# Token-mixing layer and squared-ReLU MLP with residuals, split-precision matmuls

A Trainium2 kernel in raw Bass, and a series of changes to it. Each change is traced through the code, then its result is given.

The kernel runs a token-mixing layer and then an MLP, each with a residual, over 512 tokens of width 1024. A weight product is three matmuls on high and low parts: the scalar engine writes the high parts, the vector engine the low parts, and the tensor engine accumulates in eight PSUM banks. The MLP works in four quarters of an UP and a DOWN pass with seven block products each; the sync queue loads weight blocks into ten slots, and block sums are made by Pool's accumulating DMAs or by the vector engine. At the end `weigh` multiplies the sums in `by_token` by a weight row, and `finish` scales them and adds the residual that was kept in DRAM and reloaded into `back`. Every engine has its own instruction stream, and counting semaphores order all accesses.

## The inputs

The reference program's inputs, by name, type and shape:

~~~text
x: float32 [1, 512, 1024]
norm_mix_pre: float32 [1, 1024]
norm_mix_post: float32 [1, 1024]
norm_ffn_pre: float32 [1, 1024]
norm_ffn_post: float32 [1, 1024]
w_in: float32 [1, 1024, 10240]
conv_a_w: float32 [1, 3, 1024]
conf_dw_w: float32 [1, 31, 1024]
conf_dw_b: float32 [1, 1024]
conf_ln_g: float32 [1, 1024]
conf_ln_b: float32 [1, 1024]
sgu_ln_g: float32 [1, 1024]
sgu_ln_b: float32 [1, 1024]
sgu_ws: float32 [1, 8, 128, 128]
sgu_b: float32 [1, 8, 128]
w_branch: float32 [1, 3, 1024, 1024]
w_out: float32 [1, 1024, 1024]
w_ff1: float32 [1, 1024, 4096]
w_ff2: float32 [1, 4096, 1024]
~~~

## The kernel

This version passes the check below. Parts that the changes do not touch are left out, as marked.

~~~python
from contextlib import ExitStack
import concourse.bass as bass
from concourse import mybir
F32 = mybir.dt.float32
F32R = mybir.dt.float32r
ALU = mybir.AluOpType
ACT = mybir.ActivationFunctionType
P = 128
D = 1024
SEQ = 512
KT = D // P
CH = SEQ // P
HALF = D // 2
CONV_A = 3
CONF_K = 31
PAD = CONF_K - 1
QUARTERS = 4
EPS = 1e-6
ROOT_D = 32
assert ROOT_D ** 2 == D
RING = 4
RAW = 2
WARM, WARM_AGAIN = 20, 6
V_BLOCKS = ((0, 0), (0, 1), (0, 2), (1, 0), (1, 1), (1, 2), (0, 3), (1, 3), (2, 0), (2, 1), (2, 2), (2, 3),
            (3, 0), (3, 1), (3, 2), (3, 3))
V_TURNS = {(0, 1): 1, (1, 2): 2, (2, 1): 3}
COL_A = 0
COL_CONF = COL_A + CONV_A
COL_CONF_B = COL_CONF + CONF_K
COL_LN_G = COL_CONF_B + 1
COL_LN_B = COL_LN_G + 1
COL_SGU_G = COL_LN_B + 1
COL_SGU_B = COL_SGU_G + 1
COLS = COL_SGU_B + 1
ROW_MIX_PRE, ROW_MIX_POST, ROW_FFN_PRE, ROW_FFN_POST = range(4)
U_V = 0
U_MIX = U_V + 2 * CH
PER_TILE = 6
U_GATE = U_MIX + PER_TILE * KT
U_OUT = U_GATE + 3 * 2 * KT
U_FF = U_OUT + KT
HALF_T = SEQ // 2
UP, DOWN = 0, 1
ORDER = ((1, 2, 5, 3, 6, 7, 4), (5, 1, 2, 3, 6, 7, 4))
PER_BLOCK = 2 * len(ORDER[UP])
PER_QUARTER = 2 * PER_BLOCK
UNITS = U_FF + QUARTERS * PER_QUARTER
BLOCK_UNITS = KT
SET_OF = {1: "11", 2: "12", 4: "22", 5: "22-21", 3: "21+12-11-22", 6: "21-22-11", 7: "11-21"}
X_DONE = {"11": 4, "12": 4, "22": 7, "22-21": 8, "21+12-11-22": 9, "21-22-11": 10, "11-21": 11}
H_ORDER = ("22", "22-21", "11", "12", "21+12-11-22", "21-22-11", "11-21")
H_SLOT = {"22": 4, "22-21": 0, "11-21": 0, "11": 1, "21-22-11": 1, "12": 2, "21+12-11-22": 3}
LOADED = {1: (0, 0), 2: (1, 0), 3: (1, 1), 5: (0, 0)}
ADDED = {5: (0, 1), 6: (1, 1), 4: (1, 0), 7: (0, 1)}
SLOTS = 10
def slot_of(f, product):
    return {1: 0, 2: 2, 3: 6, 7: 6}.get(product, 8 if f == DOWN else 4)
def ff_unit(q, f, product, h):
    return U_FF + q * PER_QUARTER + f * PER_BLOCK + 2 * ORDER[f].index(product) + h
def piece_of(u):
    q, n = divmod(u - U_FF, PER_QUARTER)
    f, n = divmod(n, PER_BLOCK)
    return q, f, ORDER[f][n // 2], n % 2
def stands_alone(u):
    return piece_of(u)[:3] == (QUARTERS - 1, DOWN, 7)
def is_loaded(u):
    return piece_of(u)[2] in LOADED or stands_alone(u)
def by_dma(u):
    return piece_of(u)[2] in (5, 6, 4) or stands_alone(u)
def ff_slot(u):
    _, f, product, h = piece_of(u)
    return (4 if stands_alone(u) else slot_of(f, product)) + h
def earlier_in_slot(u):
    return [v for v in range(U_FF, u) if ff_slot(v) == ff_slot(u)]
def ff_loads(u):
    many = sum(is_loaded(v) for v in earlier_in_slot(u))
    return 16 * (U_FF // RAW + 2 * many + 1 if ff_slot(u) < RAW else many + 1)
def side_loads(q, f):
    return 16 * (U_FF // RAW + 2 * (2 * q + f) + 2)
def sums_beside(q, f, h):
    return 2 * (2 * q + f) + h + 1
def sums_in_slot(u):
    return 16 * (sum(by_dma(v) for v in earlier_in_slot(u)) + 1)
def source(u, added=False):
    q, f, product, h = piece_of(u)
    k_half, n_half = (ADDED if added else LOADED)[3 if not added and stands_alone(u) else product]
    if f == DOWN:
        k_half = 1 - k_half
    at = 2 * (2 * k_half + n_half) if f == UP else CH * n_half + 2 * k_half
    return U_FF + (2 * q + f) * BLOCK_UNITS + at + h
def up_bank(q, product):
    return 4 if product == 2 else 2 * (q % 2) if product in (1, 6, 7, 4) else 2 - 2 * (q % 2)
def down_bank(q, product):
    return 6 if product == 2 else up_bank(q, product)
ON_TOP_OF = {6: 1, 7: 6, 4: 7, 3: 5}
ADDS = {1: (1, 0, 1), 2: (1, 0, 1), 5: (0, 1, -1), 3: (1, 1, -1), 6: (1, 1, -1), 7: (0, 1, -1), 4: (0, 0, 1)}
FIRST_SUMS = tuple((0, product) for product in (5, 1, 3, 4))
def is_read(q, product):
    return product != 2 or q == QUARTERS - 1
def sums_after(q, product, t):
    earlier = sum(2 * is_read(p, n) for p in range(q) for n in ORDER[DOWN])
    for n in ORDER[DOWN]:
        if n == product:
            return earlier + t + 1
        earlier += 2 * is_read(q, n)
SOURCE = {"22": "22", "11": "11", "12": "12", "22-21": "22", "11-21": "21", "21-22-11": "11",
          "21+12-11-22": "12"}
FINAL = (2, 3, 0, 1)
SQUARES = ((2, 0), (3, 0), (2, 1), (3, 1), (0, 1), (1, 1), (0, 0), (1, 0))
LAST_PRODUCT = {(1, 0): 2, (1, 1): 6, (0, 1): 7, (0, 0): 4}
TAPS_OWN = (4, 4, 3, 4)
TAPS_NEXT = (3, 3)
N_OWN, N_NEXT = sum(TAPS_OWN), sum(TAPS_NEXT)
N_LATE = CONF_K - 1 - N_OWN - N_NEXT
BLOCKS = ((0, 0), (1, 0), (2, 0), (0, 1), (1, 1), (2, 1), (3, 0), (3, 1))
BLOCK_PIECES = ([(n, piece) for n in range(2) for piece in range(CH - 1)] +
                [(n, CH - 1) for n in range(2)] +
                [(n, piece) for n in range(2, len(BLOCKS)) for piece in range(CH)])
class Count:
    def __init__(self, first, i=None, per=0):
        self.first, self.i, self.per = first, i, per
    def plus(self, n):
        return Count(self.first + n, self.i, self.per)
    def times(self, n, more=0):
        here = n * self.first + more
        return here if self.i is None else self.i * (n * self.per) + here
    @property
    def ring(self):
        return self.first % RING
    @property
    def raw(self):
        return self.first % RAW
    def loads(self):
        here = 16 * (self.first // RAW + 1)
        return here if self.i is None else self.i * (16 * self.per // RAW) + here
def build(nc, x_d, units_d, cols_d, rows_d, ws_d, bs_d, out_d):
    kept_d = nc.dram_tensor("mixed_kept", (SEQ, D), F32, kind="Internal").ap()
    with ExitStack() as ctx:
        place = {}
        def sb(name, shape, dt=F32):
            place[name] = -(-nc.sbuf_base // 32) * 32
            return ctx.enter_context(nc.sbuf_tensor(name, shape, dt))
        def over(name, shape, first, skip=0, dt=F32):
            return nc.alloc_sbuf_tensor_at(name, shape, dt, offset=place[first] + 4 * skip)
        def sem(name):
            return ctx.enter_context(nc.semaphore(name))
# ... lines 147 to 188 left out
        ps = ctx.enter_context(nc.psum_tensor("ps", [P, 8, 512], F32))
# ... lines 190 to 193 left out
        def set_over(name, first, skip=0, many=4):
            return over(name, [P, many, CH, HALF_T], first, skip * D, dt=F32R)
# ... lines 196 to 207 left out
        def plain(name, first, skip=0):
            return over(name, [P, CH, HALF_T], first, skip * D)
# ... lines 210 to 290 left out
        rectified = sem("rectified")
        hidden = sem("hidden")
        hidden_diff = sem("hidden_diff")
        set_hi_ready = sem("set_hi_ready")
        set_lo_ready = sem("set_lo_ready")
        tile_done = sem("tile_done")
        mlp_sum = sem("mlp_sum")
        out_weighted = sem("out_weighted")
        end_root = sem("end_root")
        end_rstd = sem("end_rstd")
        out_ready = sem("out_ready")
        out_stored = sem("out_stored")
        def block_whole(engine, c, half, before, first_unit):
            if c < CH - 1:
                engine.wait_ge(block_done, before + BLOCKS.index((c, half)) + 1)
            else:
                engine.wait_ge(unit_done, first_unit + CH * (half + 1))
        block = ctx.enter_context(nc.Block())
        @block.sync
        def _(sp):
            def load(unit, slot):
                sp.dma_start(raw[:, slot, :], units_d[unit]).then_inc(raw_loaded[slot], 16)
            def x_load(c):
                sp.dma_start(resid[:, c, :], x_d[c * P:(c + 1) * P, :]).then_inc(x_loaded[c], 16)
            x_load(0)
            sp.dma_start(row[0], rows_d[ROW_MIX_PRE:ROW_MIX_PRE + 1, :].to_broadcast([P, D])
                         ).then_inc(rows_loaded, 16)
            for slot in range(RAW):
                load(slot, slot)
            x_load(1)
            for slot in range(RAW):
                sp.wait_ge(w_lo_ready, slot + 1)
                load(RAW + slot, slot)
                x_load(2 + slot)
            sp.dma_start(cols[:, :, :], cols_d).then_inc(cols_loaded, 16)
            with sp.Fori(2, U_FF // RAW) as i:
                for slot in range(RAW):
                    sp.wait_ge(w_lo_ready, i * RAW + (slot - RAW + 1))
                    load(i * RAW + slot, slot)
            def ff_load(q, f, product):
                for h in range(2):
                    u = ff_unit(q, f, product, h)
                    slot = ff_slot(u)
                    if earlier_in_slot(u) and slot < RAW:
                        sp.wait_ge(summed, sums_beside(q, f, h) - 2)
                    elif earlier_in_slot(u):
                        sp.wait_ge(w_lo_ready, earlier_in_slot(u)[-1] + 1)
                    elif slot < 2:
                        sp.wait_ge(w_lo_ready, u - RAW + 1)
                    elif slot < 4:
                        sp.wait_ge(spatial_done, KT)
                        sp.wait_ge(a_step, 3 * KT)
                        sp.wait_ge(s_step, 3 * KT)
                    elif slot < 6:
                        sp.wait_ge(y_c_lo, KT)
                    elif slot < 8:
                        sp.wait_ge(mixed_in, 4 * CH)
                    else:
                        sp.wait_ge(mixed_kept[CH - 2 + h], 16)
                        sp.wait_ge(sumsq_ready, 4 * CH)
                    sp.dma_start(slots[slot], units_d[source(u)]).then_inc(raw_loaded[slot], 16)
            def side_load(q, f):
                for h in range(2):
                    sp.wait_ge(w_lo_ready, ff_unit(q, f, 1, h) + 1)
                    sp.dma_start(slots[h], units_d[source(ff_unit(q, f, 7, h), added=True)]
                                 ).then_inc(raw_loaded[h], 16)
            ff_load(0, UP, 1)
            ff_load(0, UP, 2)
            ff_load(0, UP, 5)
            for c in range(CH):
                if c == CH - 1:
                    ff_load(0, UP, 3)
                sp.wait_ge(mixed_in, 4 * c + 4)
                sp.dma_start(kept_d[c * P:(c + 1) * P, :], resid[:, c, :]).then_inc(mixed_kept[c], 16)
            side_load(0, UP)
            def behind_sums(q, f, product):
                u = ff_unit(q, f, product, 1)
                sp.wait_ge(raw_added[ff_slot(u)], sums_in_slot(u))
            for q in range(QUARTERS):
                if q == 1:
                    behind_sums(0, DOWN, 6)
                if q:
                    for product in (5, 1, 2, 3):
                        if (q, product) == (1, 2):
                            behind_sums(0, DOWN, 4)
                        ff_load(q, UP, product)
                    side_load(q, UP)
                for product in (5, 1, 2, 3):
                    if q == 0 and product == 5:
                        behind_sums(0, UP, 6)
                    elif q == 0 and product == 1:
                        behind_sums(0, DOWN, 5)
                    ff_load(q, DOWN, product)
                if q < QUARTERS - 1:
                    side_load(q, DOWN)
                else:
                    ff_load(q, DOWN, 7)
            sp.wait_ge(unit_done, ff_unit(QUARTERS - 1, UP, 4, 1) + 1)
            for c in range(CH):
                sp.wait_ge(mixed_kept[c], 16)
            sp.dma_start(end_row, rows_d[ROW_FFN_POST:ROW_FFN_POST + 1, :].to_broadcast([P, D])
                         ).then_inc(end_row_loaded, 16)
            sp.dma_start(back[:, :, :], kept_d.rearrange("(c p) n -> p c n", p=P)).then_inc(back_loaded, 16)
            for n, c in enumerate(FINAL):
                for half in range(2):
                    sp.wait_ge(out_ready, 2 * n + half + 1)
                    w = slice(half * HALF, (half + 1) * HALF)
                    sp.dma_start(out_d[c * P:(c + 1) * P, w], by_token[:, c, w]).then_inc(out_stored, 16)
            sp.wait_ge(out_stored, 16 * 2 * CH)
        @block.gpsimd
        def _(pool):
            nc.gpsimd.memset(power[:, :], -0.5).then_inc(consts_ready, 1)
            nc.gpsimd.memset(ident[:, :], 0.0).then_inc(consts_ready, 1)
            nc.gpsimd.memset(mean_of[:, :], 1.0 / D).then_inc(consts_ready, 1)
            nc.gpsimd.memset(ones[:, :].bitcast(F32), 1.0).then_inc(consts_ready, 1)
            pool.wait_ge(consts_ready, 4)
            nc.gpsimd.affine_select(out=ident[:, :], in_=ident[:, :], compare_op=ALU.not_equal,
                                    fill=1.0, base=0, pattern=[[-1, P]],
                                    channel_multiplier=1).then_inc(consts_ready, 1)
            steps = 0
            def inverse_rms(n, column, second=None):
                nonlocal steps
                pool.wait_ge(sumsq_ready, max(column, second or 0) + 1)
                other = 0.0 if second is None else sumsq[:, second:second + 1]
                nc.gpsimd.tensor_scalar(meansq[:, n:n + 1], sumsq[:, column:column + 1], other, EPS,
                                        ALU.add, ALU.add).then_inc(meansq_step, 1)
                steps += 1
                pool.wait_ge(meansq_step, steps)
                nc.gpsimd.tensor_tensor(rstd[:, n:n + 1], meansq[:, n:n + 1], power[:, 0:1],
                                        ALU.pow).then_inc(rstd_ready, 1)
            for c in range(CH):
                inverse_rms(c, c)
            def load_spatial(j, slot):
                pool.dma_start(ws_raw[:, slot, :], ws_d[j]).then_inc(spatial_loaded[slot], 16)
                pool.dma_start(bs_row[:, slot, :],
                               bs_d[j:j + 1, :].to_broadcast([P, P])).then_inc(spatial_loaded[slot], 16)
            def mask_spatial(slot, loads):
                pool.wait_ge(spatial_loaded[slot], loads)
                nc.gpsimd.affine_select(out=ws_raw[:, slot, :], in_=ws_raw[:, slot, :],
                                        compare_op=ALU.is_ge, fill=0.0, base=0, pattern=[[1, P]],
                                        channel_multiplier=-1).then_inc(ws_masked, 1)
            for j in range(2):
                load_spatial(j, j)
            pool.wait_ge(bn_ready, 3 * CH)
            nc.gpsimd.tensor_scalar(v_rstd[:, 0, :], mv[:, :, 1], 1.0, EPS, ALU.mult,
                                    ALU.add).then_inc(v_rstd_ready, 1)
            pool.wait_ge(v_rstd_ready, 1)
            nc.gpsimd.tensor_tensor(v_rstd[:, 1, :], v_rstd[:, 0, :], power[:, :],
                                    ALU.pow).then_inc(v_rstd_ready, 1)
            for j in range(KT):
                if j >= 2:
                    pool.wait_ge(s_step, 3 * (j - 1))
                    load_spatial(j, j % 2)
                mask_spatial(j % 2, 32 * (j // 2 + 1))
            for j in range(KT):
                pool.wait_ge(conf_tap, KT * (N_OWN + N_NEXT) + N_LATE * (j + 1))
                if j == 0:
                    pool.wait_ge(s_step, 3 * KT)
                    nc.gpsimd.tensor_copy(u_act[:, :], conf[:, j, :]).then_inc(chan_sum, 1)
                else:
                    pool.wait_ge(chan_sum, j)
                    nc.gpsimd.tensor_tensor(u_act[:, :], u_act[:, :], conf[:, j, :],
                                            ALU.add).then_inc(chan_sum, 1)
            for j in range(1, KT):
                pool.wait_ge(squared, j + 1)
                if j > 1:
                    pool.wait_ge(sq_sum, j - 1)
                nc.gpsimd.tensor_tensor(nrm[:, 0, :], nrm[:, 0, :], nrm[:, j, :],
                                        ALU.add).then_inc(sq_sum, 1)
            def add_block(q, f, product, halves=(0, 1)):
                for h in halves:
                    u = ff_unit(q, f, product, h)
                    slot = ff_slot(u)
                    if is_loaded(u):
                        pool.wait_ge(raw_loaded[slot], ff_loads(u))
                    else:
                        pool.wait_ge(w_lo_ready, earlier_in_slot(u)[-1] + 1)
                    pool.dma_start(slots[slot], units_d[source(u, added=True)],
                                   accum_op=ALU.add).then_inc(raw_added[slot], 16)
            for c in range(CH):
                if c == CH - 1:
# ... lines 472 to 479 left out
                    for h in range(2):
                        add_block(0, UP, 4, (h,))
                        add_block(0, DOWN, 5, (h,))
                if q == QUARTERS - 1:
                    add_block(q, DOWN, 7)
                add_block(q, DOWN, 6)
                if q < QUARTERS - 1:
                    add_block(q + 1, UP, 5)
                add_block(q, DOWN, 4)
                if q < QUARTERS - 1:
                    add_block(q + 1, DOWN, 5)
            for n, c in enumerate(FINAL):
                first = min(SQUARES.index((c, half)) for half in range(2))
                pool.wait_ge(sumsq_ready, 4 * CH + first + 1)
                nc.gpsimd.tensor_scalar(meansq[:, 3 * CH + n:3 * CH + n + 1],
                                        sumsq[:, 4 * CH + first:4 * CH + first + 1], EPS, 0.0,
                                        ALU.add, ALU.add).then_inc(meansq_step, 1)
        @block.scalar
        def _(act):
            def copy_hi(dst, src, scale=1.0):
                return nc.scalar.activation(dst, src, ACT.Copy, scale=scale)
            def split_hi(u, into=None, free=True):
                act.wait_ge(raw_loaded[u.raw], u.loads())
                if free and u.first >= RING:
                    act.wait_ge(unit_done, u.times(1, 1 - RING))
                copy_hi(w_hi[:, u.ring, :] if into is None else into,
                        raw[:, u.raw, :]).then_inc(w_hi_ready, 1)
# ... lines 507 to 518 left out
            def after(u):
                act.wait_ge(unit_done, u.times(1, 1))
            def sum_squares(n, src, dump):
                nc.scalar.activation(dump, src, ACT.Square, scale=1 / ROOT_D,
                                     accum_out=sumsq[:, n:n + 1]).then_inc(sumsq_ready, 1)
            def turned_hi(n, c, dst, banks):
                for g in range(2):
                    act.wait_ge(turned, 2 * n + g + 1)
                    copy_hi(dst[:, 4 * g:4 * g + 4, c * P:(c + 1) * P],
                            ps[:, banks + g, :].rearrange("p (k t) -> p k t", k=4)
                            ).then_inc(act_hi_ready, 1)
# ... lines 530 to 552 left out
            def mix_tile(u, j, b):
                tile = j.times(1)
                after(u)
                if j.first:
                    act.wait_ge(glu_ready, j.times(1))
                nc.scalar.activation(th, ps[:, 0, :], ACT.Tanh, scale=0.5).then_inc(th_ready, 1)
                split_hi(u.plus(RING))
                after(u.plus(1))
# ... lines 561 to 570 left out
                nc.scalar.activation(v_tile[:, :, :], by_token[:, :, bass.ds(j.times(P), P)],
                                     ACT.Copy).then_inc(v_tile_ready, 1)
                after(u.plus(2))
                if j.first:
                    act.wait_ge(prod_ready, j.times(1))
                nc.scalar.activation(h_copy, ps[:, 2, :], ACT.Copy).then_inc(h_copied, 1)
                split_hi(u.plus(2 + RING))
                after(u.plus(3))
# ... lines 579 to 582 left out
                nc.scalar.activation(y_a[:, :], prod[:, 0:SEQ], ACT.Copy,
                                     scale=cols[:, tile, COL_A:COL_A + 1]).then_inc(a_tap0, 1)
                after(u.plus(4))
                split_hi(u.plus(4 + RING))
# ... lines 587 to 601 left out
            def gate(u, n, b):
                after(u)
                if n.first >= 2:
                    act.wait_ge(gated, n.times(1, -1))
                nc.scalar.activation(duo[:, b, :], ps[:, 2 * b, :], ACT.Tanh,
                                     scale=0.5).then_inc(gate_ready, 1)
                split_hi(u.plus(RING))
            def behind_branch(u):
                after(u.plus(1))
                split_hi(u.plus(1 + RING))
# ... lines 612 to 656 left out
            def first_ff(units):
                for n in units:
                    act.wait_ge(unit_done, U_OUT + n + 1)
                    ff_hi(U_FF + n, free=False)
            def part(c):
                return slice(c % 2 * P, (c % 2 + 1) * P)
# ... lines 663 to 683 left out
            def x_difference_hi(name, done):
                act.wait_ge(x_diff, done)
                copy_hi(xs_hi[name], x_of[name][:, :, :]).then_inc(x_hi_ready, 1)
# ... lines 687 to 702 left out
            def done(q, f, product, h):
                act.wait_ge(unit_done, ff_unit(q, f, product, h) + 1)
            def split_behind(q, f, product, h):
                u = ff_unit(q, f, product, h) + RING
                if u < UNITS:
                    ff_hi(u)
            def keep(q, product, name, h=None):
# ... lines 710 to 713 left out
                else:
                    dst = h_of[name][:, 2 * h:2 * h + 2, :]
                    src = ps[:, bank + h, :].rearrange("p (e t) -> p e t", e=2)
                nc.scalar.activation(dst, src, ACT.Copy).then_inc(kept, 1)
            def rectify(q, n, name, sign):
                h = h_of[name][:, :, :]
                nc.scalar.activation(h, h, ACT.Relu, scale=sign).then_inc(rectified, 1)
                act.wait_ge(rectified, 4 * q + n)
                nc.scalar.activation(h, h, ACT.Square).then_inc(hidden, 1)
            def set_hi(q, name):
                copy_hi(hs_hi[name], h_of[SOURCE[name]][:, :, :]).then_inc(set_hi_ready, 1)
            for q in range(QUARTERS):
                done(q, UP, 1, 0)
                if q:
                    act.wait_ge(set_lo_ready, len(H_ORDER) * q)
                keep(q, 1, "22", 0)
                split_behind(q, UP, 1, 0)
# ... lines 731 to 790 left out
                set_hi(q, "12")
                for product in ORDER[DOWN]:
                    for h in range(2):
                        if ff_unit(q, DOWN, product, h) + RING < UNITS:
                            done(q, DOWN, product, 1)
                            split_behind(q, DOWN, product, h)
                    if product == 5:
                        act.wait_ge(hidden_diff, 4 * q + 4)
                        set_hi(q, "21+12-11-22")
                    elif product == 1:
                        set_hi(q, "21-22-11")
                        set_hi(q, "11-21")
                    for n, (c, half) in enumerate(SQUARES):
                        if q < QUARTERS - 1 or LAST_PRODUCT[c // 2, half] != product:
                            continue
                        act.wait_ge(mlp_sum, sums_after(q, product, c % 2))
                        if n >= 2:
                            act.wait_ge(sumsq_ready, 4 * CH + n - 1)
                        sum_squares(4 * CH + n, by_token[:, c, half * HALF:(half + 1) * HALF],
                                    ps[:, 4 + n % 2, :])
                        if (c, 1 - half) in SQUARES[:n]:
                            last = 3 * CH + FINAL.index(c)
                            act.wait_ge(sumsq_ready, 4 * CH + n + 1)
                            act.wait_ge(meansq_step, last + 1)
                            nc.scalar.activation(rstd[:, last:last + 1], sumsq[:, 4 * CH + n:4 * CH + n + 1],
                                                 ACT.Sqrt, bias=meansq[:, last:last + 1]).then_inc(end_root, 1)
        @block.vector
        def _(dve):
            def lo(dst, src, hi, scale=None):
                if scale is None:
                    return nc.vector.tensor_tensor(dst, src, hi, ALU.subtract)
                return nc.vector.scalar_tensor_tensor(out=dst, in0=src, scalar=scale, in1=hi,
                                                      op0=ALU.mult, op1=ALU.subtract)
            def split_lo(u, into=None, hi=None):
                dve.wait_ge(w_hi_ready, u.times(1, 1))
                lo(w_lo[:, u.ring, :] if into is None else into, raw[:, u.raw, :],
                   w_hi[:, u.ring, :] if hi is None else hi).then_inc(w_lo_ready, 1)
            def ff_lo(u, into=None, hi=None):
                dve.wait_ge(w_hi_ready, u + 1)
                lo(w_lo[:, u % RING, :] if into is None else into, slots[ff_slot(u)],
                   w_hi[:, u % RING, :] if hi is None else hi).then_inc(w_lo_ready, 1)
            def after(u):
                dve.wait_ge(unit_done, u.times(1, 1))
            def turned_lo(n, c, hi, dst, banks):
                for g in range(2):
                    dve.wait_ge(act_hi_ready, 2 * n + g + 1)
                    lo(dst[:, 4 * g:4 * g + 4, c * P:(c + 1) * P],
                       ps[:, banks + g, :].rearrange("p (k t) -> p k t", k=4),
                       hi[:, 4 * g:4 * g + 4, c * P:(c + 1) * P]).then_inc(act_lo_ready, 1)
# ... lines 840 to 854 left out
            def statistics(half):
                for c in range(CH):
                    dve.wait_ge(v_ready, half * CH + c + 1)
                    nc.vector.bn_stats(bn[:, c, half, :],
                                       by_token[:, c, half * HALF:(half + 1) * HALF]).then_inc(bn_ready, 1)
            for n in range(2 * CH):
                u = Count(U_V + n)
# ... lines 862 to 876 left out
            def conf_taps(tile, first, many, before):
                for n in range(many):
# ... lines 879 to 881 left out
                    nc.vector.scalar_tensor_tensor(
                        out=conf[:, tile, :], in0=glu[:, tile, k:k + SEQ],
                        scalar=cols[:, tile, COL_CONF + k:COL_CONF + k + 1], in1=conf[:, tile, :],
                        op0=ALU.mult, op1=ALU.add).then_inc(conf_tap, 1)
            def mix_tile(u, j, b, first):
                tile = j.times(1)
                own = 0
                late = 0
                def taps_own(step):
                    nonlocal own
                    done = own
                    own += TAPS_OWN[step]
                    conf_taps(tile, 1 + done, TAPS_OWN[step],
                              lambda n: j.times(N_OWN + N_NEXT, done + n))
# ... lines 896 to 1034 left out
            def part(c):
                return slice(c % 2 * P, (c % 2 + 1) * P)
            def x_lo(name, done, at=slice(0, HALF_T)):
                dve.wait_ge(x_hi_ready, done)
                lo(xs_lo[name][:, :, at], x_of[name][:, :, at], xs_hi[name][:, :, at]).then_inc(x_lo_ready, 1)
            def x_turned(c):
# ... lines 1041 to 1046 left out
                dve.wait_ge(x_hi_ready, 2 * c + 1)
                dve.wait_ge(mixed_kept[0], 16)
                dve.wait_ge(sumsq_ready, CH + 3)
                nc.vector.tensor_tensor(x_of["22-21"][:, :, part(c)], src, x_of["21"][:, :, part(c)],
                                        ALU.subtract).then_inc(x_diff, 1)
# ... lines 1052 to 1055 left out
            for c in range(CH):
                if c == CH - 1:
                    x_turned(c - 1)
                for half in range(2):
                    w = slice(half * HALF, (half + 1) * HALF)
                    dve.wait_ge(sumsq_ready, CH + 3 * c + half + 1)
                    nc.vector.tensor_tensor(by_token[:, c, w], ps[:, 2 * c + half, :], row[0][:, w],
                                            ALU.mult).then_inc(mixed_in, 1)
                dve.wait_ge(rstd_ready, CH + 2 * c + 1)
                dve.wait_ge(mixed_in, 4 * c + 2)
                nc.vector.scalar_tensor_tensor(out=resid[:, c, :], in0=by_token[:, c, :],
                                               scalar=rstd[:, CH + 2 * c:CH + 2 * c + 1],
                                               in1=resid[:, c, :], op0=ALU.mult,
                                               op1=ALU.add).then_inc(mixed_in, 1)
                dve.wait_ge(mixed_in, 4 * c + 3)
                nc.vector.tensor_tensor(by_token[:, c, :], resid[:, c, :], row[1],
# ... lines 1072 to 1083 left out
            def minus(dst, first, second):
                return nc.vector.scalar_tensor_tensor(out=dst[:, :, :], in0=first[:, :, :], scalar=-1.0,
                                                      in1=second[:, :, :], op0=ALU.mult, op1=ALU.subtract)
            def done(q, f, product, h):
                dve.wait_ge(unit_done, ff_unit(q, f, product, h) + 1)
            def split_behind(q, f, product, h):
                u = ff_unit(q, f, product, h) + RING
                if u < UNITS:
                    ff_lo(u)
            def sum_beside(q, f, h):
                slot = slots[slot_of(f, 7) + h]
                dve.wait_ge(raw_loaded[h], side_loads(q, f))
                dve.wait_ge(w_lo_ready, ff_unit(q, f, 3, h) + 1)
                nc.vector.tensor_tensor(slot, slot, slots[h], ALU.add).then_inc(summed, 1)
            def join(q, product, name, h=None):
                bank = up_bank(q, product)
                if h is None:
                    at, src = h_of[name][:, :, :], ps[:, bank:bank + 2, :].rearrange("p b (e t) -> p (b e) t", e=2)
                else:
                    at = h_of[name][:, 2 * h:2 * h + 2, :]
                    src = ps[:, bank + h, :].rearrange("p (e t) -> p e t", e=2)
                nc.vector.tensor_tensor(at, src, at, ALU.add).then_inc(joined, 1)
            def set_lo(q, name):
                dve.wait_ge(set_hi_ready, len(H_ORDER) * q + H_ORDER.index(name) + 1)
                lo(hs_lo[name], h_of[SOURCE[name]][:, :, :], hs_hi[name]).then_inc(set_lo_ready, 1)
            def difference(q, n, first, second):
                nc.vector.tensor_tensor(h_of[first if n == 1 else second][:, :, :], h_of[first][:, :, :],
                                        h_of[second][:, :, :], ALU.subtract).then_inc(hidden_diff, 1)
            def half_of(n_half):
                return slice(n_half * HALF, (n_half + 1) * HALF)
            def add_product(q, product, t):
                m_half, n_half, sign = ADDS[product]
                if sums_after(q, product, t) > 2:
                    dve.wait_ge(mlp_sum, sums_after(q, product, t) - 2)
                y = by_token[:, 2 * m_half + t, half_of(n_half)]
                src = ps[:, down_bank(q, product) + t, :]
                if (q, product) in FIRST_SUMS:
                    nc.vector.tensor_scalar(y, src, float(sign), None, ALU.mult).then_inc(mlp_sum, 1)
                else:
                    nc.vector.tensor_tensor(y, y, src, ALU.add if sign > 0 else ALU.subtract
                                            ).then_inc(mlp_sum, 1)
            def weigh(c, half):
                nc.vector.tensor_tensor(last_weighted[c][:, half_of(half)], by_token[:, c, half_of(half)],
                                        end_row[:, half_of(half)], ALU.mult).then_inc(out_weighted, 1)
            def finish(n, halves=(0, 1)):
                c = FINAL[n]
                scale = rstd[:, 3 * CH + n:3 * CH + n + 1]
                if 0 in halves:
                    dve.wait_ge(end_root, n + 1)
                    nc.vector.reciprocal(scale, scale).then_inc(end_rstd, 1)
                    dve.wait_ge(end_rstd, n + 1)
                for half in halves:
                    nc.vector.scalar_tensor_tensor(out=by_token[:, c, half_of(half)],
                                                   in0=last_weighted[c][:, half_of(half)],
                                                   scalar=scale,
                                                   in1=back[:, c, half_of(half)], op0=ALU.mult,
                                                   op1=ALU.add).then_inc(out_ready, 1)
            for q in range(QUARTERS):
                done(q, UP, 1, 0)
                split_behind(q, UP, 1, 0)
                done(q, UP, 1, 1)
                split_behind(q, UP, 1, 1)
                if q == 0:
# ... lines 1147 to 1157 left out
                if q == 0:
                    split_behind(q, UP, 2, 1)
                dve.wait_ge(kept, 5 * q + 2)
                join(q, 2, "22")
                if q:
# ... lines 1163 to 1182 left out
                if q:
                    done(q, UP, 3, 1)
                    split_behind(q, UP, 3, 1)
                    dve.wait_ge(kept, 5 * q + 5)
                    done(q, UP, 6, 0)
                    join(q, 6, "21", 0)
# ... lines 1189 to 1191 left out
                else:
                    dve.wait_ge(kept, 5)
                    done(q, UP, 6, 0)
                    join(q, 6, "21", 0)
# ... lines 1196 to 1201 left out
                done(q, UP, 7, 0)
                dve.wait_ge(kept, 5 * q + 4)
                join(q, 7, "11", 0)
                dve.wait_ge(hidden, 4 * q + 2)
                dve.wait_ge(set_lo_ready, len(H_ORDER) * q + 1)
                difference(q, 1, "22", "21")
                split_behind(q, UP, 7, 0)
# ... lines 1209 to 1220 left out
                dve.wait_ge(hidden_diff, 4 * q + 2)
                dve.wait_ge(set_lo_ready, len(H_ORDER) * q + 3)
                minus(h_of["11"], h_of["22"], h_of["11"]).then_inc(hidden_diff, 1)
                set_lo(q, "12")
                dve.wait_ge(hidden_diff, 4 * q + 3)
                dve.wait_ge(set_lo_ready, len(H_ORDER) * q + 4)
                minus(h_of["12"], h_of["11"], h_of["12"]).then_inc(hidden_diff, 1)
                if q == 0:
                    dve.wait_ge(turned, 4 * CH)
                for n, product in enumerate(ORDER[DOWN]):
                    dve.wait_ge(tile_done, len(ORDER[DOWN]) * q + n + 1)
                    if is_read(q, product) and product != 5:
                        add_product(q, product, 0)
                    if product == 3 and q < QUARTERS - 1:
                        sum_beside(q, DOWN, 1)
                    last_set = {1: "21+12-11-22", 2: "21-22-11", 3: "11-21"}.get(product)
                    if last_set:
                        set_lo(q, last_set)
                    if product == 2 and q < QUARTERS - 1:
                        sum_beside(q, DOWN, 0)
                    if q == QUARTERS - 1 and product == 6:
                        for c in (2, 3):
                            weigh(c, 0)
                    if q == QUARTERS - 1 and product == 7:
                        dve.wait_ge(out_weighted, 4)
                        finish(0)
                    if q == QUARTERS - 1 and product == 4:
                        dve.wait_ge(mlp_sum, sums_after(q, product, 0))
                        weigh(0, 0)
                        weigh(0, 1)
                    done(q, DOWN, product, 1)
                    if is_read(q, product) and product != 5:
                        add_product(q, product, 1)
                    for h in range(2):
                        if q == QUARTERS - 1 and product == 6:
                            dve.wait_ge(mlp_sum, sums_after(q, product, 1))
                            weigh(2 + h, 1)
                        split_behind(q, DOWN, product, h)
                    if product == 5:
                        for t in range(2):
                            add_product(q, product, t)
                    if q < QUARTERS - 1:
                        continue
                    if product == 2:
                        dve.wait_ge(end_row_loaded, 16)
                        dve.wait_ge(back_loaded, 16)
                    elif product == 7:
                        finish(1)
                    elif product == 4:
                        weigh(1, 1)
                        dve.wait_ge(mlp_sum, sums_after(q, product, 1))
                        weigh(1, 0)
            dve.wait_ge(out_weighted, 6)
            finish(2)
            dve.wait_ge(out_weighted, 8)
            finish(3)
        @block.tensor
        def _(pe):
            def products(bank, left_hi, left_lo, right_hi, right_lo, first, final, on_top=False):
                nc.tensor.matmul(ps[:, bank, :], left_hi, right_hi, start=first, stop=False,
                                 skip_group_check=on_top)
                nc.tensor.matmul(ps[:, bank, :], left_hi, right_lo, start=False, stop=False,
                                 skip_group_check=on_top)
                return nc.tensor.matmul(ps[:, bank, :], left_lo, right_hi, start=False, stop=final,
                                        skip_group_check=on_top)
            def ready(u):
                pe.wait_ge(w_lo_ready, u.times(1, 1))
# ... lines 1288 to 1303 left out
            def token_unit(u, piece, half, hi, low):
                ready(u)
                for c in range(CH):
                    mm = token_block(c, piece, hi, low, w_hi[:, u.ring, :], w_lo[:, u.ring, :],
                                     half * CH + c)
                mm.then_inc(unit_done, 1)
# ... lines 1310 to 1333 left out
            def s_v_block(c, n):
                u = Count(U_V + n)
                return token_block(c, n, a_hi, a_lo, w_hi[:, u.ring, :], w_lo[:, u.ring, :], c)
            def keep_warm(many):
                for _ in range(many):
                    nc.tensor.matmul(ps[:, 7, :], ones[:, :], ones[:, :].unsqueeze(1).to_broadcast([P, CH, P]),
                                     start=True, stop=True)
# ... lines 1341 to 1367 left out
            def pair(u, hi, low, b, whole=None):
                channel_unit(u, a_hi, a_lo, 2 * b)
                if whole is not None:
                    pe.wait_ge(whole, KT)
                channel_unit(u.plus(1), hi, low, 2 * b + 1)
# ... lines 1373 to 1392 left out
            def turn_between(n, piece):
                for c in range(CH - 1):
                    if (n, piece) == (BLOCKS.index((c, 1)) + 2, 1):
                        turn(CH + c, c, 2 * c)
            resident_products(U_OUT, c_hi, c_lo, a_hi, a_lo,
                              lambda piece: pe.wait_ge(merged_lo, 2 * piece + 2), turn_between)
            def on(product):
                return product in ON_TOP_OF
# ... lines 1401 to 1463 left out
SILU_TILES = {5: (0,), 6: (1, 2, 3), 7: (4, 5, 6, 7)}
def resident(buffer, n):
    return buffer[:, 2 * n:2 * n + 2, :].rearrange("p k t -> p (k t)")
def kernel(x, norm_mix_pre, norm_mix_post, norm_ffn_pre, norm_ffn_post, w_in, conv_a_w, conf_dw_w,
# ... lines 1468 to 1472 left out
    def channel_units(w):
        return w.reshape(KT, P, -1, P).transpose(2, 1, 0, 3).reshape(-1, P, D)
    def token_units(w):
        return w.reshape(CH, 2, P, 2, HALF).transpose(3, 0, 2, 1, 4).reshape(-1, P, D)
# ... lines 1477 to 1479 left out
    def interleave(*parts):
        return np.stack([channel_units(p) for p in parts], axis=1).reshape(-1, P, D)
# ... lines 1482 to 1499 left out
    ins = [nc.dram_tensor(name, a.shape, F32, kind="ExternalInput").ap() for name, a in arrays.items()]
    out = nc.dram_tensor("y_out", (SEQ, D), F32, kind="ExternalOutput").ap()
# ... lines 1502 to 1505 left out
~~~

## The check

Each version is built for the chip and then run in the instruction-level simulator with its race detector on. The run must end, and the outputs must be finite and agree with the reference within bounds. A version can fail by a data race (a PSUM bank conflict among them), a semaphore race, a deadlock, NaN or inf, wrong values, a read of memory that it has not written, or a refusal by the build. The simulator fills memory that was never written with NaN and refuses most reads of bytes that still belong to an earlier tile.

## Change 1, to the kernel above

~~~diff
--- before.py
+++ after.py
@@ -106,6 +106,7 @@
 SOURCE = {"22": "22", "11": "11", "12": "12", "22-21": "22", "11-21": "21", "21-22-11": "11",
           "21+12-11-22": "12"}
 FINAL = (2, 3, 0, 1)
+ADDED_ROWS = (2,)
 SQUARES = ((2, 0), (3, 0), (2, 1), (3, 1), (0, 1), (1, 1), (0, 0), (1, 0))
 LAST_PRODUCT = {(1, 0): 2, (1, 1): 6, (0, 1): 7, (0, 0): 4}
 TAPS_OWN = (4, 4, 3, 4)
@@ -300,6 +301,8 @@
         end_rstd = sem("end_rstd")
         out_ready = sem("out_ready")
         out_stored = sem("out_stored")
+        out_added = sem("out_added")
+        out_scaled = sem("out_scaled")
         def block_whole(engine, c, half, before, first_unit):
             if c < CH - 1:
                 engine.wait_ge(block_done, before + BLOCKS.index((c, half)) + 1)
@@ -327,8 +330,8 @@
                 for slot in range(RAW):
                     sp.wait_ge(w_lo_ready, i * RAW + (slot - RAW + 1))
                     load(i * RAW + slot, slot)
-            def ff_load(q, f, product):
-                for h in range(2):
+            def ff_load(q, f, product, halves=(0, 1)):
+                for h in halves:
                     u = ff_unit(q, f, product, h)
                     slot = ff_slot(u)
                     if earlier_in_slot(u) and slot < RAW:
@@ -361,7 +364,8 @@
                 if c == CH - 1:
                     ff_load(0, UP, 3)
                 sp.wait_ge(mixed_in, 4 * c + 4)
-                sp.dma_start(kept_d[c * P:(c + 1) * P, :], resid[:, c, :]).then_inc(mixed_kept[c], 16)
+                kept = out_d if c in ADDED_ROWS else kept_d
+                sp.dma_start(kept[c * P:(c + 1) * P, :], resid[:, c, :]).then_inc(mixed_kept[c], 16)
             side_load(0, UP)
             def behind_sums(q, f, product):
                 u = ff_unit(q, f, product, 1)
@@ -489,6 +493,12 @@
                 if q < QUARTERS - 1:
                     add_block(q + 1, DOWN, 5)
             for n, c in enumerate(FINAL):
+                if n == 2:
+                    for m, added in enumerate(ADDED_ROWS):
+                        pool.wait_ge(out_scaled, m + 1)
+                        pool.wait_ge(mixed_kept[added], 16)
+                        pool.dma_start(out_d[added * P:(added + 1) * P, :], by_token[:, added, :],
+                                       accum_op=ALU.add).then_inc(out_added, 16)
                 first = min(SQUARES.index((c, half)) for half in range(2))
                 pool.wait_ge(sumsq_ready, 4 * CH + first + 1)
                 nc.gpsimd.tensor_scalar(meansq[:, 3 * CH + n:3 * CH + n + 1],
@@ -800,6 +810,13 @@
                     elif product == 1:
                         set_hi(q, "21-22-11")
                         set_hi(q, "11-21")
+                    if q == QUARTERS - 1 and product == 7:
+                        act.wait_ge(out_weighted, 4)
+                        act.wait_ge(sumsq_ready, 4 * CH + 4)
+                        for n, c in enumerate(ADDED_ROWS):
+                            act.wait_ge(end_rstd, n + 1)
+                            nc.scalar.activation(by_token[:, c, :], last_weighted[c], ACT.Copy,
+                                                 scale=rstd[:, 3 * CH + n:3 * CH + n + 1]).then_inc(out_scaled, 1)
                     for n, (c, half) in enumerate(SQUARES):
                         if q < QUARTERS - 1 or LAST_PRODUCT[c // 2, half] != product:
                             continue
@@ -1131,6 +1148,8 @@
                 if 0 in halves:
                     dve.wait_ge(end_root, n + 1)
                     nc.vector.reciprocal(scale, scale).then_inc(end_rstd, 1)
+                    if c in ADDED_ROWS:
+                        return
                     dve.wait_ge(end_rstd, n + 1)
                 for half in halves:
                     nc.vector.scalar_tensor_tensor(out=by_token[:, c, half_of(half)],
@@ -1244,10 +1263,12 @@
                     if q == QUARTERS - 1 and product == 7:
                         dve.wait_ge(out_weighted, 4)
                         finish(0)
+                        finish(1)
                     if q == QUARTERS - 1 and product == 4:
                         dve.wait_ge(mlp_sum, sums_after(q, product, 0))
                         weigh(0, 0)
-                        weigh(0, 1)
+                        dve.wait_ge(out_weighted, 7)
+                        finish(2, (0,))
                     done(q, DOWN, product, 1)
                     if is_read(q, product) and product != 5:
                         add_product(q, product, 1)
@@ -1263,15 +1284,15 @@
                         continue
                     if product == 2:
                         dve.wait_ge(end_row_loaded, 16)
-                        dve.wait_ge(back_loaded, 16)
+                        dve.wait_ge(back_loaded, 32)
                     elif product == 7:
-                        finish(1)
+                        dve.wait_ge(mlp_sum, sums_after(q, product, 1))
+                        for c in (0, 1):
+                            weigh(c, 1)
                     elif product == 4:
-                        weigh(1, 1)
                         dve.wait_ge(mlp_sum, sums_after(q, product, 1))
                         weigh(1, 0)
-            dve.wait_ge(out_weighted, 6)
-            finish(2)
+            finish(2, (1,))
             dve.wait_ge(out_weighted, 8)
             finish(3)
         @block.tensor
~~~

The change keeps row block 2's residual in `out_d`, scales that block on the scalar engine, adds it there by an accumulating DMA, and reorders the final `weigh` and `finish` calls. Two things are to be checked: whether `out_ready` receives enough increments for every threshold in the sync engine's store loop, and whether the DMAs into `back` raise `back_loaded` to the awaited 32.

`finish(0)` handles block 2 and returns after its reciprocal. `out_ready` is raised twice by `finish(1)`, once by each half of `finish(2)` and twice by `finish(3)`: 6. The store loop still covers four blocks with `sp.wait_ge(out_ready, 2 * n + half + 1)`, up to 8. `back` receives one DMA, worth 16, against `dve.wait_ge(back_loaded, 32)`. Both waits would hang.

The DMA into `back` breaks before that. Block 2's residual goes to `out_d` through `kept = out_d if c in ADDED_ROWS else kept_d`, yet still raises `mixed_kept[2]` by 16, so the sync engine passes all four `sp.wait_ge(mixed_kept[c], 16)`. It then reads `kept_d.rearrange("(c p) n -> p c n", p=P)`, all 512 rows. Rows 256 to 383 of `kept_d` were never written and hold the simulator's NaN.

That DMA stands ahead of the store loop and awaits UP units of the last quarter, while the vector engine's wait lies in the DOWN pass that follows. The unwritten rows are read before either hang forms.

Verdict: it produces NaN or inf.

Result: the version produced NaN or inf.

~~~text
NonfiniteError: mixed_kept has 131072 nan elements, 25%
~~~

## Change 2, to the kernel above

~~~diff
--- before.py
+++ after.py
@@ -106,6 +106,7 @@
 SOURCE = {"22": "22", "11": "11", "12": "12", "22-21": "22", "11-21": "21", "21-22-11": "11",
           "21+12-11-22": "12"}
 FINAL = (2, 3, 0, 1)
+ADDED_ROWS = (2,)
 SQUARES = ((2, 0), (3, 0), (2, 1), (3, 1), (0, 1), (1, 1), (0, 0), (1, 0))
 LAST_PRODUCT = {(1, 0): 2, (1, 1): 6, (0, 1): 7, (0, 0): 4}
 TAPS_OWN = (4, 4, 3, 4)
@@ -300,6 +301,8 @@
         end_rstd = sem("end_rstd")
         out_ready = sem("out_ready")
         out_stored = sem("out_stored")
+        out_added = sem("out_added")
+        out_scaled = sem("out_scaled")
         def block_whole(engine, c, half, before, first_unit):
             if c < CH - 1:
                 engine.wait_ge(block_done, before + BLOCKS.index((c, half)) + 1)
@@ -327,8 +330,8 @@
                 for slot in range(RAW):
                     sp.wait_ge(w_lo_ready, i * RAW + (slot - RAW + 1))
                     load(i * RAW + slot, slot)
-            def ff_load(q, f, product):
-                for h in range(2):
+            def ff_load(q, f, product, halves=(0, 1)):
+                for h in halves:
                     u = ff_unit(q, f, product, h)
                     slot = ff_slot(u)
                     if earlier_in_slot(u) and slot < RAW:
@@ -361,7 +364,8 @@
                 if c == CH - 1:
                     ff_load(0, UP, 3)
                 sp.wait_ge(mixed_in, 4 * c + 4)
-                sp.dma_start(kept_d[c * P:(c + 1) * P, :], resid[:, c, :]).then_inc(mixed_kept[c], 16)
+                kept = out_d if c in ADDED_ROWS else kept_d
+                sp.dma_start(kept[c * P:(c + 1) * P, :], resid[:, c, :]).then_inc(mixed_kept[c], 16)
             side_load(0, UP)
             def behind_sums(q, f, product):
                 u = ff_unit(q, f, product, 1)
@@ -390,13 +394,18 @@
                 sp.wait_ge(mixed_kept[c], 16)
             sp.dma_start(end_row, rows_d[ROW_FFN_POST:ROW_FFN_POST + 1, :].to_broadcast([P, D])
                          ).then_inc(end_row_loaded, 16)
-            sp.dma_start(back[:, :, :], kept_d.rearrange("(c p) n -> p c n", p=P)).then_inc(back_loaded, 16)
+            sp.dma_start(back[:, 0:2, :], kept_d[0:2 * P, :].rearrange("(c p) n -> p c n", p=P)
+                         ).then_inc(back_loaded, 16)
+            sp.dma_start(back[:, 3, :], kept_d[3 * P:4 * P, :]).then_inc(back_loaded, 16)
             for n, c in enumerate(FINAL):
+                if c in ADDED_ROWS:
+                    continue
                 for half in range(2):
-                    sp.wait_ge(out_ready, 2 * n + half + 1)
+                    sp.wait_ge(out_ready, 2 * (n - len(ADDED_ROWS)) + half + 1)
                     w = slice(half * HALF, (half + 1) * HALF)
                     sp.dma_start(out_d[c * P:(c + 1) * P, w], by_token[:, c, w]).then_inc(out_stored, 16)
-            sp.wait_ge(out_stored, 16 * 2 * CH)
+            sp.wait_ge(out_stored, 16 * 2 * (CH - len(ADDED_ROWS)))
+            sp.wait_ge(out_added, 16 * len(ADDED_ROWS))
         @block.gpsimd
         def _(pool):
             nc.gpsimd.memset(power[:, :], -0.5).then_inc(consts_ready, 1)
@@ -489,6 +498,12 @@
                 if q < QUARTERS - 1:
                     add_block(q + 1, DOWN, 5)
             for n, c in enumerate(FINAL):
+                if n == 2:
+                    for m, added in enumerate(ADDED_ROWS):
+                        pool.wait_ge(out_scaled, m + 1)
+                        pool.wait_ge(mixed_kept[added], 16)
+                        pool.dma_start(out_d[added * P:(added + 1) * P, :], by_token[:, added, :],
+                                       accum_op=ALU.add).then_inc(out_added, 16)
                 first = min(SQUARES.index((c, half)) for half in range(2))
                 pool.wait_ge(sumsq_ready, 4 * CH + first + 1)
                 nc.gpsimd.tensor_scalar(meansq[:, 3 * CH + n:3 * CH + n + 1],
@@ -800,6 +815,13 @@
                     elif product == 1:
                         set_hi(q, "21-22-11")
                         set_hi(q, "11-21")
+                    if q == QUARTERS - 1 and product == 7:
+                        act.wait_ge(out_weighted, 4)
+                        act.wait_ge(sumsq_ready, 4 * CH + 4)
+                        for n, c in enumerate(ADDED_ROWS):
+                            act.wait_ge(end_rstd, n + 1)
+                            nc.scalar.activation(by_token[:, c, :], last_weighted[c], ACT.Copy,
+                                                 scale=rstd[:, 3 * CH + n:3 * CH + n + 1]).then_inc(out_scaled, 1)
                     for n, (c, half) in enumerate(SQUARES):
                         if q < QUARTERS - 1 or LAST_PRODUCT[c // 2, half] != product:
                             continue
@@ -1131,6 +1153,8 @@
                 if 0 in halves:
                     dve.wait_ge(end_root, n + 1)
                     nc.vector.reciprocal(scale, scale).then_inc(end_rstd, 1)
+                    if c in ADDED_ROWS:
+                        return
                     dve.wait_ge(end_rstd, n + 1)
                 for half in halves:
                     nc.vector.scalar_tensor_tensor(out=by_token[:, c, half_of(half)],
@@ -1244,10 +1268,12 @@
                     if q == QUARTERS - 1 and product == 7:
                         dve.wait_ge(out_weighted, 4)
                         finish(0)
+                        finish(1)
                     if q == QUARTERS - 1 and product == 4:
                         dve.wait_ge(mlp_sum, sums_after(q, product, 0))
                         weigh(0, 0)
-                        weigh(0, 1)
+                        dve.wait_ge(out_weighted, 7)
+                        finish(2, (0,))
                     done(q, DOWN, product, 1)
                     if is_read(q, product) and product != 5:
                         add_product(q, product, 1)
@@ -1263,15 +1289,15 @@
                         continue
                     if product == 2:
                         dve.wait_ge(end_row_loaded, 16)
-                        dve.wait_ge(back_loaded, 16)
+                        dve.wait_ge(back_loaded, 32)
                     elif product == 7:
-                        finish(1)
+                        dve.wait_ge(mlp_sum, sums_after(q, product, 1))
+                        for c in (0, 1):
+                            weigh(c, 1)
                     elif product == 4:
-                        weigh(1, 1)
                         dve.wait_ge(mlp_sum, sums_after(q, product, 1))
                         weigh(1, 0)
-            dve.wait_ge(out_weighted, 6)
-            finish(2)
+            finish(2, (1,))
             dve.wait_ge(out_weighted, 8)
             finish(3)
         @block.tensor
~~~

The change sends row block 2 of the residual to `out_d`, adds its scaled MLP part there by an accumulating DMA, and loads, finishes and stores the other blocks as before, partly reordered. Two things are to be checked: whether the residual's write to `out_d` has landed before the accumulating DMA starts, and whether the thresholds on `back_loaded`, `out_ready` and `out_weighted` match the new order of increments.

Block 2's residual DMA writes `out_d` and raises `mixed_kept[2]` by 16. Pool passes `pool.wait_ge(out_scaled, m + 1)` and `pool.wait_ge(mixed_kept[added], 16)` before its accumulating DMA. The Trainium skill, page "DMA: Bandwidth & Descriptors", states that the full 16 means all data has landed. The store loop skips block 2, so it never overwrites those rows.

Two DMAs fill `back` for blocks 0, 1 and 3 and give the awaited 32. `finish(0)` raises no `out_ready`; `finish(1)` gives 1 and 2, the halves of `finish(2)` 3 and 4, `finish(3)` 5 and 6. The stores of blocks 3, 0 and 1 ask for exactly these.

`weigh` reaches 4 at product 6 and 6 at product 7. `weigh(0, 0)` makes 7 before the wait for 7, and `weigh(1, 0)` makes 8 before the wait for 8. The scalar engine's wait for 4 and `sumsq_ready` at 20 let block 2's readers finish before it overwrites `by_token`. Pool's new wait follows its steps for n = 0 and 1, which `finish(0)` and `finish(1)` need, so no circle forms.

Verdict: it passes the check.

Result: the version passed the check.

## Change 3, on top of change 2

~~~diff
--- before.py
+++ after.py
@@ -106,7 +106,7 @@
 SOURCE = {"22": "22", "11": "11", "12": "12", "22-21": "22", "11-21": "21", "21-22-11": "11",
           "21+12-11-22": "12"}
 FINAL = (2, 3, 0, 1)
-ADDED_ROWS = (2,)
+ADDED_ROWS = (2, 3)
 SQUARES = ((2, 0), (3, 0), (2, 1), (3, 1), (0, 1), (1, 1), (0, 0), (1, 0))
 LAST_PRODUCT = {(1, 0): 2, (1, 1): 6, (0, 1): 7, (0, 0): 4}
 TAPS_OWN = (4, 4, 3, 4)
@@ -330,8 +330,8 @@
                 for slot in range(RAW):
                     sp.wait_ge(w_lo_ready, i * RAW + (slot - RAW + 1))
                     load(i * RAW + slot, slot)
-            def ff_load(q, f, product, halves=(0, 1)):
-                for h in halves:
+            def ff_load(q, f, product):
+                for h in range(2):
                     u = ff_unit(q, f, product, h)
                     slot = ff_slot(u)
                     if earlier_in_slot(u) and slot < RAW:
@@ -396,7 +396,6 @@
                          ).then_inc(end_row_loaded, 16)
             sp.dma_start(back[:, 0:2, :], kept_d[0:2 * P, :].rearrange("(c p) n -> p c n", p=P)
                          ).then_inc(back_loaded, 16)
-            sp.dma_start(back[:, 3, :], kept_d[3 * P:4 * P, :]).then_inc(back_loaded, 16)
             for n, c in enumerate(FINAL):
                 if c in ADDED_ROWS:
                     continue
@@ -498,7 +497,7 @@
                 if q < QUARTERS - 1:
                     add_block(q + 1, DOWN, 5)
             for n, c in enumerate(FINAL):
-                if n == 2:
+                if n == len(ADDED_ROWS):
                     for m, added in enumerate(ADDED_ROWS):
                         pool.wait_ge(out_scaled, m + 1)
                         pool.wait_ge(mixed_kept[added], 16)
@@ -1289,7 +1288,7 @@
                         continue
                     if product == 2:
                         dve.wait_ge(end_row_loaded, 16)
-                        dve.wait_ge(back_loaded, 32)
+                        dve.wait_ge(back_loaded, 16)
                     elif product == 7:
                         dve.wait_ge(mlp_sum, sums_after(q, product, 1))
                         for c in (0, 1):
~~~

The change puts row block 3 on the accumulating path beside block 2, drops its load into `back`, and lowers the `back_loaded` wait to 16. Two things are to be checked: whether no remaining instruction reads the part of `back` that is no longer loaded, and whether the `out_scaled`, `end_rstd` and `out_ready` counts are right for two added blocks.

`back[:, 0:2, :]` is loaded from rows 0 to 255 of `kept_d`, which blocks 0 and 1 still write, and the sync engine awaits their `mixed_kept` counts first. In `finish`, `if c in ADDED_ROWS:` returns before `in1=back[:, c, half_of(half)]`. So `finish(0)` and `finish(1)`, blocks 2 and 3, stop at the reciprocal, and `finish(2)` and `finish(3)` read only blocks 0 and 1. One DMA meets `dve.wait_ge(back_loaded, 16)`.

`finish(0)` and `finish(1)` need `end_root` 1 and 2, raised at product 6, and bring `end_rstd` to 1 and 2. The scalar engine awaits these in turn, with columns that match since `FINAL` begins 2, 3, and raises `out_scaled` to 1 and 2. The Trainium skill, page "TensorE: Matmul & The Clock Gate", calls that engine strict FIFO, so Pool's waits for 1 and 2 stand for blocks 2 and 3.

Two accumulating DMAs give the awaited 32 on `out_added`. `finish(2)` and `finish(3)` raise `out_ready` to 4, and the stores of blocks 0 and 1 ask for 1 to 4.

Verdict: it passes the check.

Result: the version passed the check.

## Change 4, on top of change 2

~~~diff
--- before.py
+++ after.py
@@ -375,9 +375,12 @@
                     behind_sums(0, DOWN, 6)
                 if q:
                     for product in (5, 1, 2, 3):
-                        if (q, product) == (1, 2):
-                            behind_sums(0, DOWN, 4)
-                        ff_load(q, UP, product)
+                        if product == 1:
+                            ff_load(q, UP, 1, (0,))
+                            behind_sums(q - 1, DOWN, 4)
+                            ff_load(q, UP, 1, (1,))
+                        else:
+                            ff_load(q, UP, product)
                     side_load(q, UP)
                 for product in (5, 1, 2, 3):
                     if q == 0 and product == 5:
~~~

The change splits the sync engine's load of UP product 1 into halves in every quarter after the first, and puts `behind_sums(q - 1, DOWN, 4)` between them. Two things are to be checked: whether the `raw_added` count awaited there can be reached without any load queued behind it, and whether each half's load still waits for the `summed` count that frees its slot.

The awaited sum lies in slot 9, which holds half 1 of DOWN products 5, 6 and 4, all summed by DMA. `sums_in_slot` gives 16 * (3 * (q - 1) + 3): 48, 96 and 144. On Pool's queue this sum comes just after the one for UP product 5 of quarter q, whose load is the first in `for product in (5, 1, 2, 3):`. It also waits for `w_lo_ready` past DOWN product 6 of quarter q - 1, split behind DOWN product 2. Units up to that one precede quarter q, and the sync engine has already issued their loads. Nothing behind the wait is needed.

Half h of UP product 1 goes to slot h and waits for `summed` at `sums_beside(q, f, h) - 2`, that is 4q - 1 + h. Slot h last held the DOWN side load of quarter q - 1, read by `sum_beside(q - 1, DOWN, h)`, whose number is 2 * (2 * (q - 1) + 1) + h + 1, also 4q - 1 + h. The vector engine does half 0 at product 2 and half 1 at product 3, in that order. Each slot has its own `raw_loaded`, so the load counts stay.

Verdict: it passes the check.

Result: the version passed the check.

## Change 5, on top of change 4

~~~diff
--- before.py
+++ after.py
@@ -106,7 +106,7 @@
 SOURCE = {"22": "22", "11": "11", "12": "12", "22-21": "22", "11-21": "21", "21-22-11": "11",
           "21+12-11-22": "12"}
 FINAL = (2, 3, 0, 1)
-ADDED_ROWS = (2,)
+ADDED_ROWS = (2, 3)
 SQUARES = ((2, 0), (3, 0), (2, 1), (3, 1), (0, 1), (1, 1), (0, 0), (1, 0))
 LAST_PRODUCT = {(1, 0): 2, (1, 1): 6, (0, 1): 7, (0, 0): 4}
 TAPS_OWN = (4, 4, 3, 4)
~~~

The change extends `ADDED_ROWS` to row blocks 2 and 3 and leaves every other line as it is. Two things are to be checked: whether every row of `kept_d` that the DMAs into `back` read has been written, and whether the waits on `out_scaled`, `out_ready` and `out_added` match the increments made with two added blocks.

With `ADDED_ROWS = (2, 3)`, the line `kept = out_d if c in ADDED_ROWS else kept_d` sends residual blocks 2 and 3 to `out_d`, so only rows 0 to 255 of `kept_d` are written. Each of the four DMAs still raises its own `mixed_kept[c]` by 16, and the sync engine passes every `sp.wait_ge(mixed_kept[c], 16)`. The load from `kept_d[0:2 * P, :]` finds written rows. The next, `sp.dma_start(back[:, 3, :], kept_d[3 * P:4 * P, :])`, reads rows 384 to 511, and every value there is the simulator's NaN.

The counts do match. The scalar engine raises `out_scaled` to 2 for Pool's waits of 1 and 2. `finish(2)` and `finish(3)` raise `out_ready` to 4 for thresholds 1 to 4. Two accumulating DMAs bring `out_added` to 32, as awaited.

The read alone fails. `finish(1)` returns before it would use `back[:, 3, :]`, so no output would depend on these values, but the check does not allow a load of rows that were never written.

Verdict: it produces NaN or inf.

Result: the version produced NaN or inf.

~~~text
NonfiniteError: mixed_kept has 131072 nan elements, 100%
~~~
